# A change to a kernel

A Trainium2 kernel in raw Bass. Each change is traced through the code before it is run; then its result is given, and at the end why.

## The inputs

From the reference program:

~~~python
D_MODEL = 1024
BATCH = 1
SEQ = 1024
DEPTH = 1
DEC_BATCH = 8
DEC_SEQ = 4
PAST_LEN = 4096
PAGE_SIZE = 128
N_MIXERS = 2
N_HEADS = 16
Q_LORA = 384
KV_LORA = 256
QK_NOPE = 64
QK_ROPE = 32
V_HEAD = 64
QK_HEAD = QK_NOPE + QK_ROPE
ROPE_THETA = 10000.0
ATTN_SCALE = QK_HEAD ** -0.5
Q_BLOCK = 128
CONV_W = 3
D_FF = 2816
RMS_EPS = 1e-6
LN_EPS = 1e-5
DEEPNORM_ALPHA = (2 * DEPTH) ** 0.25
DEEPNORM_BETA = (8 * DEPTH) ** -0.25
kernel_name = "mla_shortconv_convffn_deepnorm_step"
_drawn_inputs = setup_inputs
def setup_inputs(seed: int = 0) -> dict:
    key = jax.random.key(seed)
    ks = jax.random.split(key, 24)
    n_pages = PAST_LEN // PAGE_SIZE
    n_used = DEC_BATCH * n_pages
    n_pool = (n_used * 5) // 4
    nrm = jax.random.normal
    f32 = jnp.float32
    page_table = jax.random.permutation(ks[6], n_pool)[:n_used].reshape(DEC_BATCH, n_pages).astype(jnp.int32)
    return {
        'x_prompt': nrm(ks[0], (BATCH, SEQ, D_MODEL), f32),
        'x_sample': nrm(ks[1], (DEC_BATCH, DEC_SEQ, D_MODEL), f32),
        'cache_kv_latent': nrm(ks[2], (n_pool, PAGE_SIZE, KV_LORA), f32),
        'cache_k_rope': nrm(ks[3], (n_pool, PAGE_SIZE, QK_ROPE), f32),
        'state_conv_b': nrm(ks[4], (DEC_BATCH, CONV_W - 1, D_MODEL), f32),
        'state_ffn_conv': nrm(ks[5], (DEPTH, DEC_BATCH, CONV_W - 1, 2 * D_FF), f32),
        'page_table': page_table,
        'w_a_down': nrm(ks[7], (D_MODEL, Q_LORA + KV_LORA + QK_ROPE), f32) * D_MODEL ** -0.5,
        'g_q_norm': 1.0 + 0.01 * nrm(ks[8], (Q_LORA,), f32),
        'g_kv_norm': 1.0 + 0.01 * nrm(ks[9], (KV_LORA,), f32),
        'w_a_uq': nrm(ks[10], (Q_LORA, N_HEADS * QK_HEAD), f32) * Q_LORA ** -0.5,
        'w_a_uk': nrm(ks[11], (KV_LORA, N_HEADS, QK_NOPE), f32) * KV_LORA ** -0.5,
        'w_a_uv': nrm(ks[12], (KV_LORA, N_HEADS, V_HEAD), f32) * (KV_LORA ** -0.5 * DEEPNORM_BETA),
        'w_a_out': nrm(ks[13], (N_HEADS * V_HEAD, D_MODEL), f32) * ((N_HEADS * V_HEAD) ** -0.5 * DEEPNORM_BETA),
        'w_b_in': nrm(ks[14], (D_MODEL, 3 * D_MODEL), f32) * D_MODEL ** -0.5,
        'w_b_conv': nrm(ks[15], (CONV_W, D_MODEL), f32) * CONV_W ** -0.5,
        'w_b_out': nrm(ks[16], (D_MODEL, D_MODEL), f32) * (D_MODEL ** -0.5 * DEEPNORM_BETA),
        'w_f_up': nrm(ks[17], (DEPTH, D_MODEL, 2 * D_FF), f32) * D_MODEL ** -0.5,
        'w_f_conv': nrm(ks[18], (DEPTH, CONV_W, 2 * D_FF), f32) * CONV_W ** -0.5,
        'b_f_conv': 0.01 * nrm(ks[19], (DEPTH, 2 * D_FF), f32),
        'w_f_down': nrm(ks[20], (DEPTH, D_FF, D_MODEL), f32) * (D_FF ** -0.5 * DEEPNORM_BETA),
        'ln_g': 1.0 + 0.01 * nrm(ks[21], (DEPTH, 2, D_MODEL), f32),
        'ln_b': 0.01 * nrm(ks[22], (DEPTH, 2, D_MODEL), f32),
    }
def setup_inputs(seed=0):
    import zlib
    import numpy as np
    out = dict(_drawn_inputs(seed))
    spreads = {}
    factors = {'cache_kv_latent': 7.324,
     'cache_k_rope': 8.0,
     'g_q_norm': 8.0,
     'g_kv_norm': 5.411,
     'b_f_conv': 8.0,
     'ln_g': 3.815,
     'ln_b': 3.844}
    for name, (base, spread) in spreads.items():
        noise = np.random.default_rng([zlib.crc32(name.encode()), seed]).standard_normal(out[name].shape)
        drawn = base * np.exp(spread * noise) if base else spread * noise
        out[name] = __import__('jax').numpy.asarray(drawn.astype(out[name].dtype))
    for name, factor in factors.items():
        out[name] = (out[name] * factor).astype(out[name].dtype)
    return out
~~~

## The kernel

This version passes the check below. Parts that the changes do not touch are left out, as marked.

~~~python
from contextlib import ExitStack
import numpy as np
import concourse.bass as bass
from concourse import mybir
F32 = mybir.dt.float32
F32R = mybir.dt.float32r
I32 = mybir.dt.int32
ALU = mybir.AluOpType
ACT = mybir.ActivationFunctionType
AXX = mybir.AxisListType.X
P = 128
D_MODEL = 1024
# ... lines 13 to 28 left out
ALPHA = 2 ** 0.25
# ... lines 30 to 34 left out
KD = D_MODEL // P
KQ = Q_LORA // P
KC = KV_LORA // P
TT = SEQ // P + 1
# ... lines 39 to 85 left out
def project(nc, io, m, sem):
    ps = m.ps
    with ExitStack() as ctx:
# ... lines 89 to 91 left out
        def place(n, width):
            a = taken[0]
            taken[0] += n * width
            return m.ot[:, :, :].rearrange("p k t -> p (k t)")[:, a:a + n * width].rearrange("p (n w) -> p n w", n=n)
# ... lines 96 to 129 left out
        def cols(i):
            return slice(TILES[i] * P, TILES[i] * P + rows(TILES[i]))
# ... lines 132 to 301 left out
        def _(act):
            def x_hi(i):
                if i >= 3:
                    act.wait_ge(d_ps, i - 1)
                for half in range(2):
# ... lines 307 to 309 left out
                    nc.scalar.activation(xthi[:, i % 2, 4 * half:4 * half + 4, 0:rows(TILES[i])], src,
                                         ACT.Copy).then_inc(xt_hi, 1)
            def n_hi_halves(i):
                r, nt = rows(TILES[i]), cols(i)
# ... lines 314 to 316 left out
                if TILES[i] < TT - 1:
                    nc.scalar.activation(m.khi[NOPE:P, 0, nt], ps[NOPE:P, 7, 2 * P:3 * P], ACT.Copy)
                    nc.scalar.activation(m.khi[0:NOPE, 1, nt], ps[0:NOPE, 7, 3 * P:4 * P], ACT.Copy)
                nc.scalar.activation(m.cqhi[:, :, nt], v3, ACT.Copy)
                nc.scalar.activation(m.ckhi[:, :, nt], v2, ACT.Copy).then_inc(n_hi, 1)
            def squares(i):
# ... lines 323 to 327 left out
                if i == 0:
                    n = DOWN // 4
                    for g in range(4):
                        last = nc.scalar.activation(d[0:r, b, g * n:(g + 1) * n], ps[32 * g:32 * g + 32, bank, 0:n], ACT.Copy)
                else:
                    src = ps[0:r, bank:bank + 2, 0:DOWN // 2]
                    last = nc.scalar.activation(d[0:r, b, :].rearrange("p (a c) -> p a c", a=2), src, ACT.Copy)
# ... lines 335 to 343 left out
            for half in range(2):
                act.wait_ge(xt_ps, half + 1)
                src = ps[:, half, :].rearrange("p (k c) -> p k c", k=4)[:, :, 0:N_SAMPLE]
                nc.scalar.activation(xs[:, 4 * half:4 * half + 4, :], src, ACT.Copy).then_inc(xt_hi, 1)
            x_hi(1)
            for k in range(KD):
                act.wait_ge(w_in[k], 16)
                nc.scalar.activation(whi[:, k, :], wst[k], ACT.Copy).then_inc(w_hi, 1)
# ... lines 352 to 369 left out
        def _(dve):
# ... lines 371 to 384 left out
            def n_lo_halves(i):
                r, nt = rows(TILES[i]), cols(i)
# ... lines 387 to 480 left out
        half, q = ROPE // 2, self.q_staged
# ... lines 482 to 519 left out
def attend(nc, io, m, sem):
    ps = m.ps
    with ExitStack() as ctx:
# ... lines 523 to 670 left out
            def transposes(p, n):
                g, hh, r = UNITS[n]
                pe.wait_ge(pr, p * NU + n + 1)
                for j, (c, wd) in enumerate(spans(2 * g + r)):
                    t = tp_before(n) + j
                    if p * TPU + t >= 2:
                        pe.wait_ge((pt_act, pt_dve)[t % 2], p * HALF_TPU + t // 2)
                    for k in range(wd // P):
                        last = nc.tensor.transpose(ps[:, 4 + t % 2, k * P:(k + 1) * P],
                                                   prob[:, n % 2, c + k * P:c + (k + 1) * P], m.ident[:, :])
                    last.then_inc(tp, 1)
# ... lines 682 to 742 left out
        def _(act):
            def copy(out, in_):
                return nc.scalar.activation(out, in_, ACT.Copy)
# ... lines 746 to 836 left out
        def _(dve):
# ... lines 838 to 882 left out
            def o_done(p, g):
                dve.wait_ge(pv, seq(p, g) + 1)
                dve.wait_ge(iv_ok, seq(p, g) + 1)
                nc.vector.tensor_tensor(m.ot[:, p, g * 2 * P:(g + 1) * 2 * P], ps[:, 6, 0:2 * P], iv[:, :], ALU.mult).then_inc(of_ok, 1)
# ... lines 887 to 958 left out
def decode(nc, io, m, sem):
    ps = m.ps
    with ExitStack() as ctx:
# ... lines 962 to 984 left out
        tr, tr_a, tr_d = s("ct_psum"), s("ct_act"), s("ct_dve")
# ... lines 986 to 994 left out
        def _(sp):
            for f in range(2, FILLS):
                if f >= SLOTS:
                    sp.wait_ge(pv, fill_item(f - SLOTS) + 1)
                if f % 2 == 0:
                    if f >= 4:
                        sp.wait_ge(tr, ct_before(f - 4) + 1)
# ... lines 1002 to 1019 left out
        def _(pe):
# ... lines 1021 to 1047 left out
            def tiles(n):
# ... lines 1049 to 1055 left out
                for u, name in enumerate(ct_units(f)):
# ... lines 1057 to 1063 left out
                    last.then_inc(tr, 1)
            def transposes(n):
                q, step = item(n)
                pe.wait_ge(ex, n + 1)
                if n:
                    pe.wait_ge(pt_ok, n)
                if step == 1 and q:
                    pe.wait_ge(fo_ok, 2 * q)
                if step == 0:
                    last = nc.tensor.transpose(ps[0:N_SAMPLE, PB, 0:P], prob[:, n % 2, 0:N_SAMPLE], m.ident[:, :])
                else:
                    for j in range(4):
                        last = nc.tensor.transpose(ps[:, PB, j * P:(j + 1) * P], prob[:, n % 2, j * P:(j + 1) * P], m.ident[:, :])
                last.then_inc(pt_ps, 1)
# ... lines 1078 to 1138 left out
        def _(act):
            def copy(out, in_):
                return nc.scalar.activation(out, in_, ACT.Copy)
            def exp(n):
# ... lines 1143 to 1150 left out
                if step:
                    nc.scalar.activation(al[:, i:i + 1], neg[:, 1 - i:2 - i], ACT.Exp, bias=neg[:, i:i + 1], scale=-1.0)
                nc.scalar.activation(prob[:, i, 0:w], src, ACT.Exp, bias=neg[:, i:i + 1],
                                     accum_out=rs[:, i:i + 1]).then_inc(ex, 1)
            def tiles(n):
                f = filled(n)
                for u in range(0, len(ct_units(f)) if item(n)[1] else 0, 2):
                    name, at = ct_units(f)[u], ct_before(f) + u
                    act.wait_ge(tr, at + 1)
# ... lines 1160 to 1166 left out
            for n in range(ITEMS):
# ... lines 1168 to 1171 left out
                if n == O_SPLIT:
                    copy(o0[:, 0, :, :], m.ot[:, :, 0:P]).then_inc(o0_hi, 1)
            act.wait_ge(uv, 1)
            copy(m.ot[0:V_HEAD, :, SEQ:TOK], ps[0:V_HEAD, 0, :].rearrange("p (h c) -> p h c", h=PAIRS)[:, :, 0:N_SAMPLE])
            copy(m.ot[V_HEAD:P, :, SEQ:TOK], ps[V_HEAD:P, 0, :].rearrange("p (h c) -> p h c", h=PAIRS)[:, :, N_SAMPLE:64])
        @block.vector
        def _(dve):
# ... lines 1179 to 1203 left out
            def tiles(n):
# ... lines 1205 to 1208 left out
                for u in range(1, len(ct_units(f)), 2):
                    name, at = ct_units(f)[u], ct_before(f) + u
                    dve.wait_ge(tr, at + 1)
# ... lines 1212 to 1251 left out
            for n in range(ITEMS):
# ... lines 1253 to 1260 left out
                if n == O_SPLIT:
                    dve.wait_ge(o0_hi, 1)
                    nc.vector.tensor_tensor(o0[:, 1, :, :], m.ot[:, :, 0:P], f32(o0[:, 0, :, :]), ALU.subtract).then_inc(o0_lo, 1)
# ... lines 1264 to 1269 left out
def mix(nc, io, m, sem):
    ps = m.ps
    with ExitStack() as ctx:
# ... lines 1273 to 1285 left out
        tr, t_hi, t_lo = s("x1t_psum"), s("x1t_hi"), s("x1t_lo")
        vch = s("m_chain")
        block = ctx.enter_context(nc.Block())
        def cols(i):
            t = MIX[i]
            return slice(t * P, t * P + rows(t))
# ... lines 1292 to 1294 left out
        def _(sp):
# ... lines 1296 to 1300 left out
            load_x(1)
            for k, name in enumerate(("ln_g", "ln_b")):
                sp.dma_start(gb[:, k, :], io[name][0, 0:1, :].to_broadcast([P, D_MODEL])).then_inc(c_in, 16)
            load_x(2)
            for pc in range(2):
                load_up(sp, io, m, 0, pc)
            for i in range(3, TT):
                sp.wait_ge(tr, 2 * (i - 2))
                load_x(i)
        @block.tensor
        def _(pe):
            def out_samples():
                for k in range(KD):
                    for w in (whi, wlo):
                        for g in range(4):
                            mm = nc.tensor.matmul(ps[32 * g:32 * g + 32, bank(1), 0:256], m.ot[:, k, cols(1)],
                                                  f32(w[:, k, 256 * g:256 * g + 256]), start=k == 0 and w is whi, stop=k == KD - 1 and w is wlo)
                mm.then_inc(mm_ps, 1)
            def out_proj(i):
                pe.wait_ge(o_hi, i - 1)
                pe.wait_ge(o_lo, i - 1)
                pe.wait_ge(z_ok, i - 1)
                for half in range(2):
                    c = slice(512 * half, 512 * half + 512)
                    for k in range(KD):
                        out = ps[:, bank(i) + half, :]
                        nc.tensor.matmul(out, m.athi[:, k, cols(i)], whi[:, k, c], start=k == 0, stop=False)
                        nc.tensor.matmul(out, m.athi[:, k, cols(i)], wlo[:, k, c], start=False, stop=False)
                        last = nc.tensor.matmul(out, m.atlo[:, k, cols(i)], whi[:, k, c], start=False, stop=k == KD - 1)
                last.then_inc(mm_ps, 1)
            def transposes(i):
                r = rows(MIX[i])
                pe.wait_ge(x1, i + 1)
                for half in range(2):
                    u = 2 * i + half
                    if u >= 4:
                        pe.wait_ge(t_hi, u - 3)
                        pe.wait_ge(t_lo, u - 3)
                    for k in range(4):
# ... lines 1340 to 1364 stand in the diff
                for half in range(2):
                    u = 2 * i + half
                    act.wait_ge(tr, u + 1)
                    src = ps[:, 4 + u % 4, :].rearrange("p (k c) -> p k c", k=4)[:, :, 0:rows(MIX[i])]
# ... lines 1369 to 1374 stand in the diff
            for i in range(TT):
                if i + 3 < TT:
                    split_o(i + 3)
                if i == 1:
                    act.wait_ge(mm_ps, 1)
                    for g in range(4):
                        last = nc.scalar.activation(zs[:, 256 * g:256 * g + 256], ps[32 * g:32 * g + 32, bank(1), 0:256], ACT.Copy)
                    last.then_inc(zs_ok, 1)
                act.wait_ge(var_ok, i + 1)
                nc.scalar.activation(std[0:rows(MIX[i]), :], var[0:rows(MIX[i]), :], ACT.Sqrt).then_inc(std_ok, 1)
                if i == 2:
                    act.wait_ge(m.up_in[0], 16)
# ... lines 1387 to 1393 stand in the diff
            def chain(ins):
                count[0] += 1
                ins.then_inc(vch, 1)
            def settle():
                dve.wait_ge(vch, count[0])
            def lo(out, src, hi):
                return nc.vector.tensor_tensor(out, src, f32(hi), ALU.subtract)
            def split_o(i):
                dve.wait_ge(o_hi, i - 1)
                lo(m.atlo[:, :, cols(i)], m.ot[:, :, cols(i)], m.athi[:, :, cols(i)]).then_inc(o_lo, 1)
            def x1_t(i):
                for half in range(2):
                    u = 2 * i + half
                    dve.wait_ge(t_hi, u + 1)
                    src = ps[:, 4 + u % 4, :].rearrange("p (k c) -> p k c", k=4)[:, :, 0:rows(MIX[i])]
                    k4 = slice(4 * half, 4 * half + 4)
                    lo(m.atlo[:, k4, cols(i)], src, m.athi[:, k4, cols(i)]).then_inc(t_lo, 1)
            split_o(2)
            for i in range(TT):
                r, zi = rows(MIX[i]), z[0:rows(MIX[i]), i % 3, :]
                if i + 3 < TT:
                    split_o(i + 3)
                if i == 1:
                    dve.wait_ge(zs_ok, 1)
                    mixed = zs[:, :]
                else:
                    if i:
                        dve.wait_ge(mm_ps, i)
                    mixed = ps[:, bank(i):bank(i) + 2, :].rearrange("p a c -> p (a c)")
                dve.wait_ge(x_in[i % 3], 16 * (i // 3 + 1))
                nc.vector.scalar_tensor_tensor(out=zi, in0=zi, scalar=ALPHA, in1=mixed, op0=ALU.mult, op1=ALU.add).then_inc(z_ok, 1)
                dve.wait_ge(z_ok, i + 1)
                for h in range(2):
                    chain(nc.vector.bn_stats(stats[0:r, h * 6:(h + 1) * 6], zi[:, h * 512:(h + 1) * 512]))
                settle()
                chain(nc.vector.bn_aggr(mv[0:r, :], stats[0:r, :]))
                settle()
                nc.vector.tensor_scalar(var[0:r, :], mv[0:r, 1:2], LN_EPS, None, ALU.add).then_inc(var_ok, 1)
# ... lines 1432 to 1437 stand in the diff
                dve.wait_ge(n_ok, i + 1)
                nc.vector.scalar_tensor_tensor(out=zi, in0=zi, scalar=rstd[0:r, :], in1=gb[0:r, 1, :],
                                               op0=ALU.mult, op1=ALU.add).then_inc(x1, 1)
# ... lines 1441 to 1447 stand in the diff
UP = 12
DN = KD * 3
LAST = ITERS - 1
PART = [(0, 3 * P), (3 * P, 6 * P), (6 * P, TOK)]
Y_GROUPS = [(0, 1), (2, 3), (4, 5), (6, 7), (8,)]
Y_BANK = [4, 6, 2, 4, 6, 2, 4, 6, 2]
Y_BEFORE = [0, 0, 0, 1, 2, 3, 4, 5, 6]
Y_VECTOR = [0, 3, 8]
Y_SCALAR = [t for t in range(TT) if t not in Y_VECTOR]
def load_up(sp, io, m, n, pc):
    sp.dma_start(m.stage[:, pc % 2, :].rearrange("p (k c) -> p k c", k=KD), io["w_f_up"].rearrange("o (k p) n -> p (o k) n", p=P)
                 [:, :, bass.ds((pc % 2) * D_FF + (pc // 2) * P + n * (2 * P), P)]).then_inc(m.up_in[pc % 2], 16)
def ffn(nc, io, m, sem):
    ps = m.ps
    with ExitStack() as ctx:
        def sb(name, shape, dt=F32):
            return ctx.enter_context(nc.sbuf_tensor(name, shape, dt))
        ust = m.stage[:, :, :].rearrange("p i (k c) -> p i k c", k=KD)
        u_hi = [m.u0_hi] + [sb(f"up_hi{i}", [P, KD, P], F32R) for i in range(1, 4)]
        u_lo = [m.u0_lo] + [sb(f"up_lo{i}", [P, KD, P], F32R) for i in range(1, 4)]
        dst = sb("down_stage", [P, 2, D_MODEL])
        d_hi, d_lo = sb("down_hi", [P, 2, D_MODEL], F32R), sb("down_lo", [P, 2, D_MODEL], F32R)
        u = [sb(f"conv_in{i}", [P, UW]) for i in range(2)]
        v = [sb(f"conv_out{i}", [P, UW]) for i in range(2)]
        a_hi, a_lo = sb("gated_hi", [P, 2, TOK], F32R), sb("gated_lo", [P, 2, TOK], F32R)
        cwi = sb("conv_now", [P, 4, 2, 2])
        stats, mv = sb("f_stats", [P, TT, 12]), sb("f_mean_var", [P, TT, 2])
        total, neg, ssq = sb("f_total", [P, TT]), sb("f_neg_mean", [P, TT]), sb("f_squares", [P, TT])
        var, std, rstd, tmp = (sb(f"f_{n}", [P, TT]) for n in ("var_eps", "std", "rstd", "tmp"))
        ring = [m.stage[:, 0, :], m.stage[:, 1, :], dst[:, 0, :], dst[:, 1, :]]
        y = [ring[t % 4] for t in range(TT)]
        gb = [m.ot[:, :, k * P:(k + 1) * P] for k in range(2)]
        hrow = [v[i // 4][32 * (i % 4):32 * (i % 4) + 18, 0:D_MODEL] for i in range(6)]
        s = sem
        u_in = m.up_in
        d_in = [s("down_in0"), s("down_in1")]
        us_hi, us_lo, ds_hi, ds_lo = m.us_hi, m.us_lo, s("down_split_hi"), s("down_split_lo")
        up, ev, dn, add = m.up, s("up_copied"), s("down_psum"), s("down_added")
        cw_ok, st, hs, c1, c2, cv = s("conv_now_ok"), s("states_in"), s("states_out"), s("conv_1"), s("conv_2"), s("conv_done")
# ... lines 1487 to 1489 left out
        c_in, tr, var_ok, std_ok = s("f_consts"), s("y_psum"), s("f_var_ok"), s("f_std_ok")
# ... lines 1491 to 1506 left out
        def _(sp):
            def up_piece(n, pc, first):
                if first and pc < 2:
                    return
                sp.wait_ge(us_hi, 4 * n + pc - 1)
# ... lines 1512 to 1524 left out
                up_piece(n, 3, first)
            iteration(0, True)
            with sp.Fori(1, ITERS) as n:
                iteration(n, False)
            sp.wait_ge(ot_tr, 2)
            for k, name in enumerate(("ln_g", "ln_b")):
                sp.dma_start(gb[k], eighths(io[name][0, 1:2, :].to_broadcast([P, D_MODEL]))).then_inc(c_in, 16)
            sp.wait_ge(us_lo, 4 * ITERS)
            sp.wait_ge(ds_lo, ITERS)
            for t in range(TT):
                sp.wait_ge(y_ok, t + 1)
                to = io["y_prompt"][0, t * P:(t + 1) * P, :] if t < TT - 1 else io["y_sample"].rearrange("b t d -> (b t) d")
                sp.dma_start(to, y[t][0:rows(t), :]).then_inc(y_out[t % 4], 16)
            for t in range(4):
                sp.wait_ge(y_out[t], 16 * ((TT - 1 - t) // 4 + 1))
            sp.wait_ge(h_out, 6 * 32)
        @block.gpsimd
        def _(pool):
            def split(n, pc, used):
                pool.wait_ge(u_in[pc % 2], (2 * n + pc // 2 + 1) * 16)
                pool.wait_ge(up, used)
                pool.nop(nofuse=True)
                nc.gpsimd.tensor_copy(u_hi[pc][:, :, :], ust[:, pc % 2, :, :]).then_inc(us_hi, 1)
            def states_in(n, pc, first):
                if not (first and pc < 2):
                    pool.wait_ge(cv, 4 * n + pc - 1)
                    pool.nop(nofuse=True)
                c = (pc % 2) * FT + pc // 2
                nc.gpsimd.tensor_copy(padded(u[pc % 2], 0, 2),
                                      m.state[:, :].rearrange("p (b r c) -> p b r c", b=DEC_BATCH, r=2)
                                      [:, :, :, bass.ds(c + n * 2, 1)].rearrange("p b r o -> p b (r o)")).then_inc(st, 1)
            def states_out(n, pc, copied):
                pool.wait_ge(ev, UP * n + copied)
                pool.nop(nofuse=True)
                c = (pc % 2) * FT + pc // 2
                dst_ = m.hs[:, bass.ds(c + n * 2, 1), :].rearrange("p o s -> p (o s)")
                nc.gpsimd.tensor_copy(dst_[:, 0:2], u[pc % 2][:, SEQ:SEQ + 2])
                nc.gpsimd.tensor_copy(dst_[:, 2:18].rearrange("p (b r) -> p b r", r=2), padded(u[pc % 2], 4, 2)).then_inc(hs, 1)
            def iteration(n, first, last):
# ... lines 1564 to 1569 stand in the diff
                states_out(n, 1, 6)
                if not last:
                    split(n + 1, 1, UP * n + 6)
                if not first:
                    pool.wait_ge(dn, DN * n)
                for j in range(2):
                    pool.wait_ge(d_in[j], 16 * n + 16)
                    pool.nop(nofuse=True)
                    ins = nc.gpsimd.tensor_copy(d_hi[:, j, :], dst[:, j, :])
                ins.then_inc(ds_hi, 1)
                states_in(n, 3, first)
                states_out(n, 2, 11 if last else 9)
                if not last:
                    split(n + 1, 2, UP * n + 9)
# ... lines 1584 to 1590 stand in the diff
            iteration(LAST, False, True)
            for i in range(6):
                at = i * D_MODEL, min((i + 1) * D_MODEL, 2 * D_FF)
                pool.wait_ge(h_sb, min(2 * i + 2, CT // 4))
                pool.dma_start(io["ffn_conv_prompt"].rearrange("o b r f -> (o b r) f")[:, at[0]:at[1]],
                               hrow[i][0:2, 0:at[1] - at[0]]).then_inc(h_out, 16)
                pool.dma_start(io["ffn_conv_sample"].rearrange("o b r f -> (o b r) f")[:, at[0]:at[1]],
                               hrow[i][2:18, 0:at[1] - at[0]]).then_inc(h_out, 16)
        @block.tensor
        def _(pe):
            def mm3(o, ws, xs, first, last):
                nc.tensor.matmul(o, ws[0], xs[0], start=first, stop=False)
                nc.tensor.matmul(o, ws[0], xs[1], start=False, stop=False)
                return nc.tensor.matmul(o, ws[1], xs[0], start=False, stop=last)
            def up_piece(n, pc, first):
                pe.wait_ge(us_hi, 4 * n + pc + 1)
                pe.wait_ge(us_lo, 4 * n + pc + 1)
                for c in range(2 if first and pc == 0 else 0, 3):
                    unit = 3 * pc + c
                    if not (first and unit < 4):
                        pe.wait_ge(ev, UP * n + unit - 3)
                    x = slice(CH * c, CH * c + CH)
                    for k in range(KD):
                        last = mm3(ps[:, unit % 4, 0:CH], [u_hi[pc][:, k, :], u_lo[pc][:, k, :]],
                                   [m.athi[:, k, x], m.atlo[:, k, x]], k == 0, k == KD - 1)
                    last.then_inc(up, 1)
            def down(n):
                pe.wait_ge(ds_hi, n + 1)
                pe.wait_ge(ds_lo, n + 1)
                def products(unit, j):
                    d, c = unit // 3, unit % 3
                    x, w = slice(CH * c, CH * c + CH), slice(d * P, (d + 1) * P)
                    return mm3(ps[:, 4 + unit % 4, 0:CH], [d_hi[:, j, w], d_lo[:, j, w]], [a_hi[:, j, x], a_lo[:, j, x]], j == 0, j == 1)
                pe.wait_ge(ah, 2 * n + 1)
                pe.wait_ge(al, 2 * n + 1)
                pe.wait_ge(add, DN * n)
                for unit in range(4):
                    products(unit, 0)
                pe.wait_ge(ah, 2 * n + 2)
                pe.wait_ge(al, 2 * n + 2)
                for unit in range(DN):
                    if unit >= 4:
                        pe.wait_ge(add, DN * n + unit - 3)
                        products(unit, 0)
                    products(unit, 1).then_inc(dn, 1)
# ... lines 1636 to 1644 left out
            def up_part(pc, c):
                unit = 6 + 2 * c + pc - 2
                pe.wait_ge(us_hi, 4 * LAST + pc + 1)
                pe.wait_ge(us_lo, 4 * LAST + pc + 1)
                pe.wait_ge(ev, UP * LAST + unit - (1 if c == 0 else 3))
                x = slice(*PART[c])
                o = ps[:, (unit + 2) % 4, 0:PART[c][1] - PART[c][0]]
                for k in range(KD):
                    last = mm3(o, [u_hi[pc][:, k, :], u_lo[pc][:, k, :]], [m.athi[:, k, x], m.atlo[:, k, x]], k == 0, k == KD - 1)
                last.then_inc(up, 1)
            def y_transposes(t):
# ... lines 1656 to 1661 left out
                for k in range(KD):
                    last = nc.tensor.matmul(ps[0:r, Y_BANK[t] + k // 4, (k % 4) * P:(k % 4 + 1) * P],
                                               m.ot[:, k, t * P:t * P + r], m.ident[:, :], start=k % 4 == 0, stop=False, is_transpose=True)
                last.then_inc(ot_tr, 1)
            def y_products(t):
# ... lines 1667 to 1673 left out
                        nc.tensor.matmul(o, a_hi[:, j, x], d_lo[:, j, w], start=False, stop=False)
                        last = nc.tensor.matmul(o, a_lo[:, j, x], d_hi[:, j, w], start=False, stop=j == 1)
                last.then_inc(tr, 1)
            def state_rows(h):
                if h == 0:
                    pe.wait_ge(hs, 4 * ITERS)
                    pe.wait_ge(ev, UP * ITERS)
                if h >= 2:
                    pe.wait_ge(h_sb, h - 1)
                for k in range(4):
                    last = nc.tensor.transpose(ps[0:18, h % 2, k * P:(k + 1) * P], m.hs[:, 4 * h + k, :], m.ident[:, :])
                last.then_inc(h_ps, 1)
            up_piece(LAST, 0, False)
            down(LAST - 1)
            up_piece(LAST, 1, False)
            for pc in (2, 3):
                up_part(pc, 0)
            y_transposes(0)
            y_transposes(1)
            for pc in (2, 3):
                up_part(pc, 1)
            pe.wait_ge(ds_hi, ITERS)
            pe.wait_ge(ds_lo, ITERS)
            pe.wait_ge(ah, 2 * LAST + 1)
            pe.wait_ge(al, 2 * LAST + 1)
            y_products(0)
            y_products(1)
            y_transposes(2)
            y_products(2)
            for pc in (2, 3):
                up_part(pc, 2)
            for t in range(3, TT):
                y_transposes(t)
                if t == 6:
                    for h in range(4):
                        state_rows(h)
                y_products(t)
            for h in range(4, CT // 4):
# ... lines 1712 to 1717 stand in the diff
                    act.wait_ge(cv, 4 * n + pc - 1)
                    act.wait_ge(hs, 4 * n + pc - 1)
                for c in range(3):
# ... lines 1721 to 1726 stand in the diff
                        nc.scalar.activation(u[i][:, 2 + CH * c:2 + SEQ], src[:, 0:CH - N_SAMPLE], ACT.Copy)
                        nc.scalar.activation(padded(u[i], 2, DEC_SEQ), src[:, CH - N_SAMPLE:CH].rearrange("p (b t) -> p b t", t=DEC_SEQ),
                                             ACT.Copy).then_inc(ev, 1)
                act.wait_ge(ev, UP * n + 3 * pc + 3)
                act.wait_ge(st, 4 * n + pc + 1)
                act.wait_ge(cw_ok, n + 1)
                act.wait_ge(al, 2 * n + j)
                nc.scalar.activation(v[i][:, 0:CW], u[i][:, 2:UW], ACT.Identity, scale=cwi[:, 2, i, j:j + 1],
                                     bias=cwi[:, 3, i, j:j + 1]).then_inc(c1, 1)
            def gate(n, j):
                act.wait_ge(cv, 4 * n + 2 * j + 2)
                nc.scalar.activation(v[1][:, 0:CW], v[1][:, 0:CW], ACT.Silu).then_inc(sl, 1)
                act.wait_ge(pd, 2 * n + j + 1)
                act.wait_ge(dn, DN * n)
                for src, o in zip(both(v[0]), (a_hi[:, j, 0:SEQ], a_hi[:, j, SEQ:TOK].rearrange("p (b t) -> p b t", t=DEC_SEQ))):
                    last = nc.scalar.activation(o, src, ACT.Copy)
# ... lines 1743 to 1748 stand in the diff
                piece(n, 3, first)
                gate(n, 1)
            def evict_part(pc, c):
                i, unit, (a, b) = pc % 2, 6 + 2 * c + pc - 2, PART[c]
                act.wait_ge(up, UP * LAST + unit + 1)
                src = ps[:, (unit + 2) % 4, 0:b - a]
                if c < 2:
                    nc.scalar.activation(u[i][:, 2 + a:2 + b], src, ACT.Copy).then_inc(ev, 1)
                else:
                    nc.scalar.activation(u[i][:, 2 + a:2 + SEQ], src[:, 0:SEQ - a], ACT.Copy)
                    nc.scalar.activation(padded(u[i], 2, DEC_SEQ), src[:, SEQ - a:TOK - a].rearrange("p (b t) -> p b t", t=DEC_SEQ),
                                         ACT.Copy).then_inc(ev, 1)
                act.wait_ge(ev, UP * LAST + unit + 1)
                a, b = a, (b if c < 2 else CW)
                nc.scalar.activation(v[i][:, a:b], u[i][:, 2 + a:2 + b], ACT.Identity, scale=cwi[:, 2, i, 1:2],
                                     bias=cwi[:, 3, i, 1:2]).then_inc(p_c1, 1)
            def gate_part(c):
                a, b = PART[c]
                act.wait_ge(p_cv, 2 * c + 2)
                nc.scalar.activation(part_of(v[1], c), part_of(v[1], c), ACT.Silu).then_inc(p_sl, 1)
                act.wait_ge(p_pd, c + 1)
                if c < 2:
                    nc.scalar.activation(a_hi[:, 1, a:b], v[0][:, a:b], ACT.Copy).then_inc(p_ah, 1)
                else:
                    nc.scalar.activation(a_hi[:, 1, a:SEQ], v[0][:, a:SEQ], ACT.Copy)
                    nc.scalar.activation(a_hi[:, 1, SEQ:TOK].rearrange("p (b t) -> p b t", t=DEC_SEQ), both(v[0])[1],
                                         ACT.Copy).then_inc(p_ah, 1)
            def y_std(i):
                g, r = slice(Y_GROUPS[i][0], Y_GROUPS[i][-1] + 1), rows(Y_GROUPS[i][0])
                act.wait_ge(var_ok, i + 1)
                nc.scalar.activation(std[0:r, g], var[0:r, g], ACT.Sqrt).then_inc(std_ok, 1)
            def state_rows(h):
                i = h // 2
                act.wait_ge(h_ps, h + 1)
                nc.scalar.activation(hrow[i][:, h % 2 * 512:h % 2 * 512 + 512], ps[0:18, h % 2, :], ACT.Copy).then_inc(h_sb, 1)
            def moments(t):
                r, at = rows(t), 3 * Y_SCALAR.index(t)
                act.wait_ge(tr, t + 1)
                if at:
                    act.wait_ge(sums_ok, at)
                nc.scalar.activation(u_hi[0][0:r, :, :], eighths(y_sums(t)), ACT.Copy, accum_out=total[0:r, t:t + 1]).then_inc(sums_ok, 1)
                act.wait_ge(sums_ok, at + 1)
                nc.scalar.activation(neg[0:r, t:t + 1], total[0:r, t:t + 1], ACT.Copy, scale=-1.0 / D_MODEL).then_inc(sums_ok, 1)
# ... lines 1792 to 1800 stand in the diff
                iteration(n, False)
            piece(LAST, 0, False)
            piece(LAST, 1, False)
            gate(LAST, 0)
            act.wait_ge(cv, 4 * LAST + 2)
            act.wait_ge(hs, 4 * LAST + 2)
            act.wait_ge(st, 4 * ITERS)
            act.wait_ge(al, 2 * LAST + 1)
            act.wait_ge(dn, DN * LAST)
            for c in range(2):
                for pc in (2, 3):
                    evict_part(pc, c)
                gate_part(c)
            moments(1)
            y_std(0)
            moments(2)
            for pc in (2, 3):
                evict_part(pc, 2)
            gate_part(2)
            y_std(1)
            moments(4)
            act.wait_ge(p_al, 3)
            for h in range(2):
                state_rows(h)
            moments(5)
            for h in range(2, 4):
                state_rows(h)
            y_std(2)
            moments(6)
            moments(7)
            y_std(3)
            y_std(4)
            for h in range(4, CT // 4):
                state_rows(h)
        @block.vector
        def _(dve):
            def lo(out, src, hi):
                return nc.vector.tensor_tensor(out, src, f32(hi), ALU.subtract)
            def split(n, pc):
                dve.wait_ge(us_hi, 4 * n + pc + 1)
                lo(u_lo[pc][:, :, :], ust[:, pc % 2, :, :], u_hi[pc][:, :, :]).then_inc(us_lo, 1)
            def conv(n, pc):
                i, j = pc % 2, pc // 2
                dve.wait_ge(c1, 4 * n + pc + 1)
                nc.vector.scalar_tensor_tensor(out=v[i][:, 0:CW], in0=u[i][:, 1:UW - 1], scalar=cwi[:, 1, i, j:j + 1], in1=v[i][:, 0:CW],
                                               op0=ALU.mult, op1=ALU.add).then_inc(c2, 1)
                dve.wait_ge(c2, 4 * n + pc + 1)
                nc.vector.scalar_tensor_tensor(out=v[i][:, 0:CW], in0=u[i][:, 0:UW - 2], scalar=cwi[:, 0, i, j:j + 1], in1=v[i][:, 0:CW],
                                               op0=ALU.mult, op1=ALU.add).then_inc(cv, 1)
            def gated(n, j):
                dve.wait_ge(sl, 2 * n + j + 1)
                nc.vector.tensor_tensor(v[0][:, 0:CW], v[0][:, 0:CW], v[1][:, 0:CW], ALU.mult).then_inc(pd, 1)
                dve.wait_ge(ah, 2 * n + j + 1)
                for src, o, h in zip(both(v[0]), (a_lo[:, j, 0:SEQ], a_lo[:, j, SEQ:TOK].rearrange("p (b t) -> p b t", t=DEC_SEQ)),
                                     (a_hi[:, j, 0:SEQ], a_hi[:, j, SEQ:TOK].rearrange("p (b t) -> p b t", t=DEC_SEQ))):
                    last = lo(o, src, h)
                last.then_inc(al, 1)
            def adds(n, units=range(DN)):
                for unit in units:
                    d, c = unit // 3, unit % 3
                    dve.wait_ge(dn, DN * n + unit + 1)
                    y = m.ot[:, d, CH * c:CH * c + CH]
                    nc.vector.tensor_tensor(y, y, ps[:, 4 + unit % 4, 0:CH], ALU.add).then_inc(add, 1)
            def iteration(n, first, last):
                if not first:
                    dve.wait_ge(al, 2 * n)
                nc.vector.tensor_copy(cwi[:, :, :, :], m.cw[:, :].rearrange("p (w i f) -> p w i f", w=4, i=2)
                                      [:, :, :, bass.ds(n * 2, 2)]).then_inc(cw_ok, 1)
                dve.wait_ge(cw_ok, n + 1)
# ... lines 1870 to 1876 stand in the diff
                conv(n, 1)
                gated(n, 0)
                if not last:
                    split(n + 1, 1)
                dve.wait_ge(ds_hi, n + 1)
                lo(d_lo[:, :, :], dst[:, :, :], d_hi[:, :, :]).then_inc(ds_lo, 1)
                conv(n, 2)
                if not last:
                    split(n + 1, 2)
                conv(n, 3)
                gated(n, 1)
                if not last:
                    split(n + 1, 3)
# ... lines 1890 to 1896 stand in the diff
                iteration(n, False, False)
            count = [0]
            def chain(ins):
                count[0] += 1
                ins.then_inc(vch, 1)
            def settle():
                dve.wait_ge(vch, count[0])
            def conv_part(pc, c):
                i, at, (a, b) = pc % 2, 2 * c + pc - 1, PART[c]
                b = b if c < 2 else CW
                dve.wait_ge(p_c1, at)
                nc.vector.scalar_tensor_tensor(out=v[i][:, a:b], in0=u[i][:, 1 + a:1 + b], scalar=cwi[:, 1, i, 1:2], in1=v[i][:, a:b],
                                               op0=ALU.mult, op1=ALU.add).then_inc(p_c2, 1)
                dve.wait_ge(p_c2, at)
                nc.vector.scalar_tensor_tensor(out=v[i][:, a:b], in0=u[i][:, a:b], scalar=cwi[:, 0, i, 1:2], in1=v[i][:, a:b],
                                               op0=ALU.mult, op1=ALU.add).then_inc(p_cv, 1)
            def gated_part(c):
                a, b = PART[c]
                dve.wait_ge(p_sl, c + 1)
                nc.vector.tensor_tensor(part_of(v[0], c), part_of(v[0], c), part_of(v[1], c), ALU.mult).then_inc(p_pd, 1)
                dve.wait_ge(p_ah, c + 1)
                if c < 2:
                    lo(a_lo[:, 1, a:b], v[0][:, a:b], a_hi[:, 1, a:b]).then_inc(p_al, 1)
                else:
                    lo(a_lo[:, 1, a:SEQ], v[0][:, a:SEQ], a_hi[:, 1, a:SEQ])
                    lo(a_lo[:, 1, SEQ:TOK].rearrange("p (b t) -> p b t", t=DEC_SEQ), both(v[0])[1],
                       a_hi[:, 1, SEQ:TOK].rearrange("p (b t) -> p b t", t=DEC_SEQ)).then_inc(p_al, 1)
            def moments(t):
                r = rows(t)
                dve.wait_ge(tr, t + 1)
                for h in range(2):
                    last = nc.vector.bn_stats(stats[0:r, t, h * 6:(h + 1) * 6], ps[0:r, Y_BANK[t] + h, :])
                chain(last)
                settle()
                chain(nc.vector.bn_aggr(mv[0:r, t, :], stats[0:r, t, :]))
            def variances(i):
                settle()
                for t in Y_GROUPS[i]:
                    r = rows(t)
# ... lines 1936 to 2017 left out
def program(nc, io):
    with ExitStack() as ctx:
# ... lines 2020 to 2025 left out
        m.ps = ctx.enter_context(nc.psum_tensor("banks", [P, 8, 512], F32))
# ... lines 2027 to 2029 left out
        m.ot = sb("o_t", [P, KD, TOK])
# ... lines 2031 to 2063 left out
        with ExitStack() as late:
# ... lines 2065 to 2068 left out
            m.us_hi, m.us_lo, m.up = sem("up_split_hi"), sem("up_split_lo"), sem("up_psum")
            m.athi, m.atlo = (lb(n, [P, KD, TOK]) for n in ("act_hi", "act_lo"))
# ... lines 2071 to 2106 left out
~~~

## The check

Each version is built for the chip and then run in the instruction-level simulator with its race detector on. The run must end, and the outputs must be finite and agree with the reference within bounds. A version can fail by a data race, a semaphore race, a deadlock, NaN or inf, wrong values, a read of memory that it has not written, or a refusal by the build. The simulator fills memory that was never written with NaN and refuses most reads of bytes that still belong to an earlier tile.

## Change 1, to the kernel above

~~~diff
--- before.py
+++ after.py
@@ -1340,25 +1340,27 @@
                         last = nc.tensor.transpose(ps[:, 4 + u % 4, k * P:k * P + r],
                                                    z[0:r, i % 3, (4 * half + k) * P:(4 * half + k + 1) * P], m.ident[0:r, 0:r])
                     last.then_inc(tr, 1)
-            def first_up(c):
+            def first_up(c, ks=range(KD)):
                 pe.wait_ge(m.us_hi, 1)
                 pe.wait_ge(m.us_lo, 1)
                 pe.wait_ge(t_lo, 2 * (MIX.index((CH * c + CH - 1) // P) + 1))
                 pe.wait_ge(z_ok, TT - 1)
                 x = slice(CH * c, CH * c + CH)
-                for k in range(KD):
+                for k in ks:
                     nc.tensor.matmul(ps[:, c, 0:CH], m.u0_hi[:, k, :], m.athi[:, k, x], start=k == 0, stop=False)
                     nc.tensor.matmul(ps[:, c, 0:CH], m.u0_hi[:, k, :], m.atlo[:, k, x], start=False, stop=False)
                     last = nc.tensor.matmul(ps[:, c, 0:CH], m.u0_lo[:, k, :], m.athi[:, k, x], start=False, stop=k == KD - 1)
-                last.then_inc(m.up, 1)
+                if ks[-1] == KD - 1:
+                    last.then_inc(m.up, 1)
             out_samples()
             for i in range(TT - 2):
                 out_proj(i + 2)
                 transposes(i)
+            transposes(TT - 2)
             first_up(0)
-            transposes(TT - 2)
-            first_up(1)
+            first_up(1, range(0, 4))
             transposes(TT - 1)
+            first_up(1, range(4, KD))
         @block.scalar
         def _(act):
             def x1_t(i):
@@ -1369,6 +1371,14 @@
                     k4 = slice(4 * half, 4 * half + 4)
                     nc.scalar.activation(m.ot[:, k4, cols(i)], src, ACT.Copy, scale=ALPHA)
                     nc.scalar.activation(m.athi[:, k4, cols(i)], src, ACT.Copy).then_inc(t_hi, 1)
+            def x1_t_last():
+                u = 2 * (TT - 1)
+                src = [ps[:, 4 + (u + half) % 4, :].rearrange("p (k c) -> p k c", k=4) for half in range(2)]
+                for half in range(2):
+                    act.wait_ge(tr, u + half + 1)
+                    nc.scalar.activation(m.athi[:, 4 * half:4 * half + 4, cols(TT - 1)], src[half], ACT.Copy).then_inc(t_hi, 1)
+                for half in range(2):
+                    nc.scalar.activation(m.ot[:, 4 * half:4 * half + 4, cols(TT - 1)], src[half], ACT.Copy, scale=ALPHA)
             def split_o(i):
                 nc.scalar.activation(m.athi[:, :, cols(i)], m.ot[:, :, cols(i)], ACT.Copy).then_inc(o_hi, 1)
             split_o(2)
@@ -1387,7 +1397,7 @@
                     nc.scalar.activation(m.u0_hi[:, :, :].rearrange("p k c -> p (k c)"), m.stage[:, 0, :], ACT.Copy).then_inc(m.us_hi, 1)
                 if i >= 1:
                     x1_t(i - 1)
-            x1_t(TT - 1)
+            x1_t_last()
         @block.vector
         def _(dve):
             count = [0]
@@ -1432,6 +1442,8 @@
                 dve.wait_ge(c_in, 32)
                 nc.vector.scalar_tensor_tensor(out=zi, in0=zi, scalar=mv[0:r, 0:1], in1=gb[0:r, 0, :],
                                                op0=ALU.subtract, op1=ALU.mult).then_inc(n_ok, 1)
+                if i == TT - 1:
+                    x1_t(TT - 3)
                 dve.wait_ge(var_ok, i + 1)
                 dve.wait_ge(std_ok, i + 1)
                 refined_rsqrt(nc, rstd[0:r, :], std[0:r, :], var[0:r, :], tmp[0:r, :], chain, settle)
@@ -1441,7 +1453,7 @@
                 if i == 2:
                     dve.wait_ge(m.us_hi, 1)
                     lo(m.u0_lo[:, :, :].rearrange("p k c -> p (k c)"), m.stage[:, 0, :], m.u0_hi[:, :, :].rearrange("p k c -> p (k c)")).then_inc(m.us_lo, 1)
-                if i >= 1:
+                if i >= 1 and i != TT - 2:
                     x1_t(i - 1)
             x1_t(TT - 1)
 ITERS = FT // 2
@@ -1564,6 +1576,8 @@
                 states_in(n, 0, first)
                 states_in(n, 1, first)
                 states_out(n, 0, 3)
+                if first:
+                    pool.wait_ge(us_hi, 4)
                 if not last:
                     split(n + 1, 0, UP * n + 3)
                 states_in(n, 2, first)
@@ -1584,7 +1598,6 @@
                 states_out(n, 3, 12)
                 if not last:
                     split(n + 1, 3, UP * n + 12)
-            pool.wait_ge(us_hi, 4)
             iteration(0, True, False)
             with pool.Fori(1, ITERS - 1) as n:
                 iteration(n, False, False)
@@ -1712,6 +1725,9 @@
                 state_rows(h)
         @block.scalar
         def _(act):
+            def first_split(pc):
+                act.wait_ge(u_in[pc % 2], (pc // 2 + 1) * 16)
+                nc.scalar.activation(u_hi[pc][:, :, :], ust[:, pc % 2, :, :], ACT.Copy).then_inc(us_hi, 1)
             def piece(n, pc, first):
                 i, j = pc % 2, pc // 2
                 if not (first and pc < 2):
@@ -1721,6 +1737,8 @@
                     unit = 3 * pc + c
                     act.wait_ge(up, UP * n + unit + 1)
                     src = ps[:, unit % 4, 0:CH]
+                    if first and unit == 2:
+                        first_split(2)
                     if c < 2:
                         nc.scalar.activation(u[i][:, 2 + CH * c:2 + CH * c + CH], src, ACT.Copy).then_inc(ev, 1)
                     else:
@@ -1743,6 +1761,8 @@
                 last.then_inc(ah, 1)
             def iteration(n, first):
                 piece(n, 0, first)
+                if first:
+                    first_split(3)
                 piece(n, 1, first)
                 gate(n, 0)
                 piece(n, 2, first)
@@ -1792,9 +1812,7 @@
                 act.wait_ge(sums_ok, at + 2)
                 nc.scalar.activation(u_hi[0][0:r, :, :], eighths(y_sums(t)), ACT.Square, bias=neg[0:r, t:t + 1],
                                      accum_out=ssq[0:r, t:t + 1]).then_inc(sums_ok, 1)
-            for pc in range(1, 4):
-                act.wait_ge(u_in[pc % 2], (pc // 2 + 1) * 16)
-                nc.scalar.activation(u_hi[pc][:, :, :], ust[:, pc % 2, :, :], ACT.Copy).then_inc(us_hi, 1)
+            first_split(1)
             act.wait_ge(z_ok, 1)
             iteration(0, True)
             with act.Fori(1, LAST) as n:
@@ -1870,7 +1888,9 @@
                 if not first:
                     adds(n - 1, range(DN // 2))
                 conv(n, 0)
-                if not first:
+                if first:
+                    split(0, 3)
+                else:
                     adds(n - 1, range(DN // 2, DN))
                 if not last:
                     split(n + 1, 0)
@@ -1890,7 +1910,7 @@
             for a in u:
                 last = nc.vector.memset(a[:, 0:2], 0.0)
             last.then_inc(z_ok, 1)
-            for pc in range(1, 4):
+            for pc in range(1, 3):
                 split(0, pc)
             iteration(0, True, False)
             with dve.Fori(1, LAST) as n:
~~~

### Trace

1. Hunks, in order.
- a. mix, PE: `first_up` takes a k range; the tail becomes transposes(7), first_up(0), first_up(1, 0..3), transposes(8), first_up(1, 4..7). Banks 0, 1, 4 to 7; `tr`, `t_lo`, `m.up`.
- b. mix, ACT: new `x1_t_last`; both `athi` copies with `t_hi` first, then both `m.ot` copies. Banks `4 + (16 + half) % 4` = 4, 5.
- c. `x1_t(TT - 1)` on ACT becomes `x1_t_last()`.
- d. mix, DVE: `x1_t(TT - 3)` = x1_t(6) moves into trip i = 8.
- e. DVE skips `x1_t(i - 1)` at i = 7.
- f, g. ffn, Pool: `wait_ge(us_hi, 4)` moves behind `states_out(0, 0, 3)`.
- h to k. ffn, ACT: `first_split(1)` in the preamble, `first_split(2)` inside piece(0, 0) at unit 2, `first_split(3)` after piece(0, 0). `u_in`, `us_hi`, `u_hi`.
- l, m. ffn, DVE: `split(0, 3)` moves behind conv(0, 0). `us_lo`, `u_lo[3]`.

2. Constants. TT = 1024/128 + 1 = 9, KD = 8, TOK = 1024 + 32 = 1056. Three chunks of CH cover TOK, so CH = 352. MIX is left out; `out_samples` uses `cols(1)` for the samples, so MIX[1] = 8. x1_t_last drops the `0:rows` cut of `src`, which fits only if MIX[8] is a prompt tile; tile 8 stands at index 1, so the rows are 128 and [P,4,128] matches [P,4,128].

3. DVE order of `x1_t` after d and e. Trips 1..6 run x1_t(0..5). Trip 7 runs none. Trip 8 runs x1_t(6) in the middle and x1_t(7) at its end. After the loop comes x1_t(8). `t_lo` still counts u = 0..17 in order, 18 in all.

4. Does the late x1_t(6) make a cycle? It waits `t_hi` ≥ 13, 14. ACT runs x1_t(6) at the end of its trip 7, after `var_ok` ≥ 8 and `tr` ≥ 13, 14. transposes(6) waits `x1` ≥ 7 and `t_lo` ≥ 9, 10 (x1_t(4), DVE trip 5); it follows out_proj(8), which needs `z_ok` ≥ 7. All are met before DVE trip 8. transposes(7), u = 14, 15, waits `x1` ≥ 8 and `t_lo` ≥ 11, 12 (x1_t(5), trip 6). transposes(8), u = 16, 17, waits `x1` ≥ 9 and `t_lo` ≥ 13, 14, which x1_t(6) gives before `x1` reaches 9. first_up(1) waits at most for x1_t(7) if tile 5 has index 7 or less; with samples at index 1 and the rest ascending it has index 6, `t_lo` ≥ 14. x1_t(7) needs only ACT trip 8 and transposes(7). No cycle arises in the printed lines.

5. Split accumulation in bank 1. transposes(8) writes banks 4 and 5 between k = 3 and k = 4 of first_up(1). The Trainium skill, "PSUM — Partial Sum Buffer", says a first matmul clears the written bits of its own bank only, so bank 1 keeps its group. `ks[-1] == KD - 1` holds for range(8) and range(4, 8); `m.up` still gets 2. `z_ok` ≥ 8 covers DVE's read of `mixed` up to trip 7 and the wait is unchanged.

6. Banks 4 and 5 in the old ACT `x1_t`. The order per half was: `m.ot` copy, then `athi` copy with `.then_inc(t_hi, 1)`. DVE does `dve.wait_ge(t_hi, u + 1)` and then reads `ps[:, 4 + u % 4, :]` in `lo`. The increment sat on ACT's last read of that bank, so the two engines never read the bank together.

7. The same banks in `x1_t_last`. ACT issues:
- A1: `athi` copy from bank 4, `t_hi` → 17;
- A2: `athi` copy from bank 5, `t_hi` → 18;
- A3: `m.ot` copy from bank 4, no wait, no increment;
- A4: `m.ot` copy from bank 5, likewise.
DVE's x1_t(8) waits `t_hi` ≥ 17 and reads bank 4 (D1), then waits `t_hi` ≥ 18 and reads bank 5 (D2).
Is D1 ordered with A3? D1 is released by A1 only. A3 is preceded by `act.wait_ge(tr, ...)` alone; ACT has no wait on `t_lo` between A2 and A3, and DVE waits on nothing that A3 raises. D2 against A4 is the same: D2 is released by A2 while A3 and A4 are still queued. All four accesses span 128 partitions, so they share every quadrant of the bank. The Trainium skill, "PSUM — Partial Sum Buffer", states that two engines on one bank and quadrant at once raise a collision, ScalarE read with VectorE read included, and that the readers then get wrong data. The missing order holds on every schedule: D1/A3 on bank 4 and D2/A4 on bank 5 form a PSUM bank conflict. The data read is the same bytes and nobody writes them, so the fault is the bank rule alone.

8. Writes of A3 and A4 to `m.ot` at cols(8). Earlier readers are the two `split_o(8)` calls: ACT's own in trip 5, and DVE's `o_lo`, which out_proj(8) waited for before `tr` reached 17. That order is closed by `act.wait_ge(tr, u + half + 1)`. Later readers are in the ffn block; the block boundary is not printed.

9. ffn, `us_hi` counting. Mix gives 1, first_split(1..3) give 2, 3, 4, all from ACT in order. Pool's first increment is split(1, 0), now right behind `pool.wait_ge(us_hi, 4)`, so value 5 still follows 4. `states_in` and `states_out` ahead of the wait do not touch `us_hi`.

10. ffn, cycles. first_split(2) waits `up` ≥ 3 and `u_in[0]` ≥ 32. PE's unit 2 needs `us_hi`, `us_lo` ≥ 1. SP's piece 2 needs `us_hi` ≥ 1 by the printed wait; its further waits are left out. DVE's preamble split(0, 2) waits `us_hi` ≥ 3, and only then reaches `cw_ok`. ACT gives `us_hi` = 3 inside the c loop, before `act.wait_ge(cw_ok, n + 1)` and after `z_ok`, which the memsets raise first. `st` ≥ 1 comes from states_in(0, 0), no longer behind `us_hi` ≥ 4, which hunks f and g make possible. first_split(3) waits `u_in[1]` ≥ 32; SP's piece 3 waits `us_hi` ≥ 2, met by first_split(1). DVE split(0, 3) waits `us_hi` ≥ 4 after conv(0, 0), and `us_lo` counts 2, 3, 4, then 5 from split(1, 0). PE's wait `us_lo` ≥ 4 for piece 3 is still met by the right increment. The chain runs through.

11. Stage reuse. `ust` slot 1 is refilled for (1, 1) after `us_hi` ≥ 4; the matching `us_lo` wait lies in lines 1512 to 1524, left out. `u_hi[2]` and `u_hi[3]` are written under their own names before PE and DVE read them, by the `us_hi` waits.

12. Weighing. Counts, shapes and wait chains close in steps 3 to 5 and 9 to 10. The one fault is step 7: ACT's trailing `m.ot` copies read banks 4 and 5 with no order against DVE's `lo` reads of the same banks. It lies in mix, before any ffn change runs. The verdict depends on the detector treating two reads of one bank as a conflict, as the hardware does. The forecast is a data race by PSUM bank conflict.

Verdict before the run: it fails with a data race (chance of passing: 42 in 100).

### Result

The version failed with a data race.

~~~text
PsumBankConflict: PSUM bank conflict (core 0): DVE READ(banks) and the earlier Activation READ(banks) both use PSUM bank 4, partitions 0-31, and nothing orders them: the earlier instruction is Activation instruction #750 and engine DVE is only synchronized with Activation instructions through #748.
Prior Instruction I-14821 : ACT Activation out=[dt.float32@o_t_set+896:[[8448, 128], [1056, 4], [1, 128]]] in=[dt.float32@banks_set+2048:[[4096, 128], [1, 512]], 0, 1.189207115002721, 0] func=ActivationFunctionType.Copy 
Current Instruction I-15107 : DVE TensorTensor wait:S[x1t_hi]>=17 out=[dt.float32r@act_lo_set+896:[[8448, 128], [1056, 4], [1, 128]]] in=[dt.float32@banks_set+2048:[[4096, 128], [1, 512]], dt.float32@act_hi_set+896:[[8448, 128], [1056, 4], [1, 128]]] op=AluOpType.subtract  update:S[x1t_lo]++1
~~~

## Trying a fix

Step 7 found this: the message pairs its A3 (Activation #750, bank 4) with D1, released through #748 by `x1t_hi` >= 17. Each trailing `m.ot` copy needs DVE's matching `t_lo`; waiting there keeps both `athi` copies first.

~~~diff
--- before.py
+++ after.py
@@ -1379,4 +1379,5 @@
                     nc.scalar.activation(m.athi[:, 4 * half:4 * half + 4, cols(TT - 1)], src[half], ACT.Copy).then_inc(t_hi, 1)
                 for half in range(2):
+                    act.wait_ge(t_lo, u + half + 1)
                     nc.scalar.activation(m.ot[:, 4 * half:4 * half + 4, cols(TT - 1)], src[half], ACT.Copy, scale=ALPHA)
             def split_o(i):
~~~

DVE raises `t_lo` to 17 and 18 on its reads of banks 4 and 5, so A3 and A4 follow them. Those reads need only `t_hi` 17 and 18, already raised by A1 and A2, so no cycle arises. All `t_lo` increments come from DVE in order, and no count changes. The remaining risk is a fault in the moved ffn splits or the left-out SP waits, which this first fault could have hidden. Chance of passing: 88 in 100.

The patched version passed the check.

The run confirms that the two `t_lo` waits remove the reported conflict and that the rest of the change passes the check; the patched version was not run on a chip. They cure the fault and keep both `athi` copies first. Given up is any overlap of each `m.ot` copy with DVE's read of its bank. Putting each `m.ot` copy back before its half's `t_hi` increment would also mend it, but undo that reordering. The ffn hunks were not tested alone.

## Why change 1 failed

The deciding rule comes from the Trainium skill, "PSUM — Partial Sum Buffer": two engines must not touch one bank and quadrant at once, reads against reads included.

Before the change, `.then_inc(t_hi, 1)` sat on ACT's last read of each bank, and that order protected DVE's `lo`.

A chip would be harmed when the reads overlap: the skill page reports a collision error and mostly wrong data for colliding readers (not run on a chip here).

The trace in hindsight. Step 7 decided it, and it holds: its pair on bank 4 is the pair in the message. The message does not name its second pair, on bank 5; the patched version orders that pair too.

The result settles the doubt of step 12: the detector counts two reads of one bank as a conflict. Steps 2 and 4 inferred the order of MIX, whose definition is left out. The offset 896 = 7 × 128, with 128 columns per k, shows that the last index is prompt tile 7. Steps 8, 10 and 11 rested on the unprinted block boundary and SP waits; the patched version keeps those lines and hunks and passes, which settles them for this check only.

To carry over. When a change moves a semaphore increment onto an earlier instruction, check whether the engine still reads or writes the same PSUM bank and quadrant after it. If the engine released by that increment touches that bank and quadrant too, its accesses need an order against those later ones, even if both only read.
